# A change to a kernel

A Trainium2 kernel in Tile. Each change is traced through the code before it is run; then its result is given, and at the end why.

## The inputs

From the reference program:

~~~python
D_MODEL = 2048
BATCH = 1
SEQ = 256
DEPTH = 1
EPS = 1e-6
BLOCK = 128
NEG_INF = -1e30
MLA_HEADS = 8
MLA_NOPE = 128
MLA_ROPE = 64
MLA_V = 128
MLA_Q_RANK = 512
MLA_KV_RANK = 256
MLA_QK = MLA_NOPE + MLA_ROPE
ROPE_THETA = 10000.0
SWA_HEADS = 16
SWA_KV_HEADS = 2
SWA_HD = 64
SWA_GROUP = SWA_HEADS // SWA_KV_HEADS
WINDOW = 128
N_BUCKETS = 32
MAX_DISTANCE = 128
PEER_HEADS = 8
PEER_NKEYS = 128
PEER_N = PEER_NKEYS * PEER_NKEYS
PEER_DQ = 256
PEER_TOPK = 16
PEER_CHUNK = 64
MLA_OUT = MLA_HEADS * MLA_V
SWA_OUT = SWA_HEADS * SWA_HD
MIX_WIDTH = MLA_OUT + SWA_OUT
IN_SPLITS = (MLA_Q_RANK, MLA_KV_RANK, MLA_ROPE, SWA_HEADS * SWA_HD, SWA_KV_HEADS * SWA_HD, SWA_KV_HEADS * SWA_HD)
IN_COLS = sum(IN_SPLITS)
GRID_W = 64
DA_HEADS = 4
DA_HEAD_DIM = 128
DA_WIDTH = DA_HEADS * 2 * DA_HEAD_DIM
Q_BLOCK = 128
NA_HEADS = 8
NA_HEAD_DIM = 128
NA_WIDTH = NA_HEADS * NA_HEAD_DIM
NA_KH_MAX = 8
NA_KW = 16
D_FF = 4 * D_MODEL
N_BRANCHES = 2
IN_COLS_2 = sum(IN_SPLITS_2)
def setup_inputs(seed=0):
    out = dict(first_inputs(seed))
    for name, value in second_inputs(seed + 1).items():
        if name != "x":
            out[name + "_2"] = value
    return out
def setup_inputs(seed=0):
    import zlib
    import numpy as np
    out = dict(_drawn_inputs(seed))
    spreads = {}
    factors = {'swa_sinks': 2.759, 'lam_k1_2': 64.0, 'na_rpb_2': 4.796, 'lam_k2_2': 3.724}
    for name, (base, spread) in spreads.items():
        noise = np.random.default_rng([zlib.crc32(name.encode()), seed]).standard_normal(out[name].shape)
        drawn = base * np.exp(spread * noise) if base else spread * noise
        out[name] = __import__('jax').numpy.asarray(drawn.astype(out[name].dtype))
    for name, factor in factors.items():
        out[name] = (out[name] * factor).astype(out[name].dtype)
    return out
~~~

## The kernel

This version passes the check below. Parts that the changes do not touch are left out, as marked.

~~~python
from contextlib import ExitStack
import numpy as np
import concourse.bass as bass
import concourse.tile as tile
from concourse import mybir
F32 = mybir.dt.float32
F32R = mybir.dt.float32r
BF16 = mybir.dt.bfloat16
I32 = mybir.dt.int32
U32 = mybir.dt.uint32
AF = mybir.ActivationFunctionType
ALU = mybir.AluOpType
AX = mybir.AxisListType
PSUM = bass.MemoryType.PSUM
DRAM = bass.MemoryType.DRAM
P = 128
S = 256
D = 2048
EPS = 1e-6
NEG = -1e30
NBLK = 128
N0 = 64
NPARK = 36
TPB = 4
W_IN_COLS = [(1856, 256), (832, 512), (1344, 512), (512, 320), (0, 512)]
# ... lines 26 to 37 stand in the diff
    0x3dcccccd, 0x3d99940e, 0x3d6655c3, 0x3d2cba15, 0x3d0186e2, 0x3cc24350, 0x3c91ad39, 0x3c5a7bf1,
    0x3c23d70a, 0x3bf5b9b0, 0x3bb8449c, 0x3b8a2e77, 0x3b4f3e37, 0x3b1b690d, 0x3ae91528, 0x3aaec98e,
    0x3a83126f, 0x3a44948c, 0x3a136a16, 0x39dd1726, 0x39a5cb5f, 0x3978a814, 0x393a7753, 0x390bd472,
], np.uint32).view(np.float32)
INV_FREQ_2 = np.array([
    0x3f800000, 0x3f5dafd7, 0x3f3ff911, 0x3f263de0, 0x3f0ff59a, 0x3ef953cf, 0x3ed7e89b, 0x3ebaf81b,
    0x3ea1e89b, 0x3e8c3504, 0x3e72d423, 0x3e5247ed, 0x3e361887, 0x3e1db040, 0x3e088d77, 0x3dec7fd6,
# ... lines 45 to 50 left out
], np.uint32).view(np.float32)
PACK = {}
def _pack_columns():
    c = 0
    for name, n in [("g1", 16), ("gqa", 4), ("gkva", 2), ("gout", 16), ("g2", 16), ("gpre", 16), ("gmlp", 16),
# ... lines 56 to 61 left out
class HL:
    def __init__(self, his, los, per):
        self.his, self.los, self.per = his, los, per
    def hi(self, k):
        return self.his[k // self.per][:, k % self.per, :]
    def lo(self, k):
        return self.los[k // self.per][:, k % self.per, :]
    def from_k(self, n):
        return HL(self.his[n // self.per:], self.los[n // self.per:], self.per)
class Net:
# ... lines 72 to 77 left out
    def col(self, name, k=0, n=1):
        c = PACK[name][0] + k
        return self.pack[:, c:c + n]
    def unit(self, src, n):
        nc = self.nc
        raw = self.stream.tile([P, 1024], F32, name="raw")
        nc.sync.dma_start(raw[:, :n], src)
        hi = self.stream.tile([P, 1024], F32R, name="hi")
        nc.scalar.activation(hi[:, :n], raw[:, :n], AF.Copy)
# ... lines 87 to 89 left out
    def bank(self, tag="mm"):
        t = self.psum.tile([P, 512], F32, name=tag, tag=tag, bufs={"mm": 4, "tr": 2, "at": 2}[tag])
        return t
    def linear(self, x, nk, src, widths, evac, base=0, k0=0, ktot=None, lat0=0, fill=None):
        mm = self.nc.tensor.matmul
        ktot = ktot or nk
        off = base
        for c, n in enumerate(widths):
            ps = [self.bank(), self.bank()]
            for j in range(nk // 2):
                o = off + (k0 // 2 + j) * P * 2 * n
                hi, lo = self.unit(src[o:o + P * 2 * n].rearrange("(p f) -> p f", p=P), 2 * n)
                for kk in range(2):
                    k = 2 * j + kk
                    wh, wl = hi[:, kk * n:(kk + 1) * n], lo[:, kk * n:(kk + 1) * n]
                    for t in range(2):
                        o = ps[t][:, :n]
                        sh = x.hi(lat0 + k)[:, t * P:(t + 1) * P]
                        sl = x.lo(lat0 + k)[:, t * P:(t + 1) * P]
                        mm(o, sh, wh, start=(k == 0), stop=False)
                        mm(o, sh, wl, start=False, stop=False)
                        mm(o, sl, wh, start=False, stop=(k == nk - 1))
                if fill is not None:
                    fill(c * (nk // 2) + j)
            off += P * ktot * n
            for t in range(2):
                evac(c, t, ps[t][:, :n])
    def split_t(self, src, ks, x, gain=None, tag="tr"):
        nc = self.nc
        ks = list(ks)
        for i in range(0, len(ks), 2):
            tr = self.bank(tag)
            for j, k in enumerate(ks[i:i + 2]):
                for t in range(2):
                    nc.tensor.transpose(tr[:, j * 256 + t * P:j * 256 + (t + 1) * P], src(t, k), self.ident)
            for j, k in enumerate(ks[i:i + 2]):
                v = tr[:, j * 256:(j + 1) * 256]
                if gain is None:
                    nc.scalar.activation(x.hi(k), v, AF.Copy)
                    nc.vector.tensor_tensor(x.lo(k), v, x.hi(k).bitcast(F32), op=ALU.subtract)
                else:
                    g = gain(k)
                    nc.scalar.activation(x.hi(k), v, AF.Copy, scale=g)
                    nc.vector.scalar_tensor_tensor(x.lo(k), v, g, x.hi(k).bitcast(F32),
# ... lines 134 to 143 stand in the diff
        jv = j[:, :n]
        if len(src.shape) == 3:
            jv = jv.rearrange("p (a b) -> p a b", a=src.shape[1])
        self.nc.scalar.activation(jv, src, AF.Square, accum_out=out)
    def bcast(self, pool, src, n, name):
        t = pool.tile([P, n], F32, name=name)
        self.nc.gpsimd.dma_start(t, bass.AP(tensor=src.tensor, offset=src.offset, ap=[[0, P], [1, n]]))
        return t
    def run(self):
        nc, tc, ctx, a = self.nc, self.tc, self.ctx, self.a
        self.const = ctx.enter_context(tc.tile_pool(name="const", bufs=1, reuse_waits="tile"))
        self.junk = ctx.enter_context(tc.tile_pool(name="junkp", bufs=1, reuse_waits="tile"))
        self.stream = ctx.enter_context(tc.tile_pool(name="stream", bufs=3, reuse_waits="tile"))
        self.psum = ctx.enter_context(tc.tile_pool(name="ps", bufs=1, space=PSUM))
        self.dram = ctx.enter_context(tc.tile_pool(name="dr", bufs=1, space=DRAM))
        const = self.const
        self.pack = const.tile([P, PACK_W], F32, name="pack")
        self.mhalf = const.tile([P, 32], F32, name="mhalf")
        nc.vector.memset(self.mhalf, -0.5)
        ip = const.tile([P, P], F32, name="ip")
        nc.gpsimd.iota(ip, pattern=[[1, P]], base=0, channel_multiplier=-1, allow_small_or_imprecise_dtypes=True)
        self.ident = const.tile([P, P], F32, name="ident")
        nc.vector.tensor_scalar(self.ident, ip, 0.0, None, op0=ALU.is_equal)
        self.iota = const.tile([P, P], F32, name="iota")
        nc.gpsimd.iota(self.iota, pattern=[[1, P]], base=0, channel_multiplier=0,
                       allow_small_or_imprecise_dtypes=True)
        self.hD = self.dram.tile([2, P, D], F32, name="hD")
        self.h2D = self.dram.tile([2, P, D], F32, name="h2D")
        self.xp_stack = ExitStack()
        self.xp = self.xp_stack.enter_context(tc.tile_pool(name="xtp", bufs=1, side="right", reuse_waits="tile"))
        self.block1()
        self.peer_blocks()
        self.block2()
    def load_rows(self, dst, src):
        for hf in range(2):
            for t in range(2):
                self.nc.gpsimd.dma_start(dst[:, t, hf * 1024:(hf + 1) * 1024], src[t][:, hf * 1024:(hf + 1) * 1024])
    def xt_tiles(self, pool, **kw):
        his, los = [], []
        for i in range(2):
            hi = pool.tile([P, 8, S], F32R, name=f"xh{i}", **kw)
            his.append(hi)
            lo = pool.tile([P, 8, S], F32R, name=f"xl{i}", **kw)
            los.append(lo)
        return HL(his, los, 8)
    def rope_tables(self, pool, posf):
        nc = self.nc
        ang = pool.tile([P, 2, 32], F32, name="ang")
        for t in range(2):
            nc.vector.tensor_scalar(ang[:, t], self.col("invf", 0, 32), posf[:, t:t + 1], None, op0=ALU.mult)
        magic = 12582912.0
        k = pool.tile([P, 2, 32], F32, name="rk")
        nc.vector.tensor_scalar(k, ang, float(1.0 / (2.0 * np.pi)), magic, op0=ALU.mult, op1=ALU.add)
        nc.vector.tensor_scalar(k, k, magic, None, op0=ALU.subtract)
        c1 = np.float32(6.28125)
        c2 = np.uint32(np.float32(2.0 * np.pi - float(c1)).view(np.uint32) & np.uint32(0xFFFFF000)).view(np.float32)
        c3 = np.float32(2.0 * np.pi - float(c1) - float(c2))
        r = pool.tile([P, 2, 32], F32, name="rr")
        nc.vector.scalar_tensor_tensor(r, k, -float(c1), ang, op0=ALU.mult, op1=ALU.add)
        nc.vector.scalar_tensor_tensor(r, k, -float(c2), r, op0=ALU.mult, op1=ALU.add)
# ... lines 204 to 208 left out
        nc.scalar.activation(sh, r, AF.Sin, scale=0.5)
# ... lines 210 to 215 left out
    def t5_bias(self, pool, s8, posf, prow):
        nc = self.nc
        w = s8("t5w", [P, 7, P])
        n, acc, posrow, prev = w[:, 0:2], w[:, 2:4], w[:, 4:6].rearrange("p a b -> p (a b)"), w[:, 6]
# ... lines 220 to 229 left out
        nc.vector.tensor_scalar(acc, n, 16.0, None, op0=ALU.min)
# ... lines 231 to 252 left out
        for pc in range(4):
            both = s8("t5oh", [P, 2, 16 * P], BF16)
# ... lines 255 to 263 left out
        def look(g, pc):
            for u in range(2):
# ... lines 266 to 272 left out
                nc.vector.tensor_reduce(bm[c0 // P][:, :, c0 % P:c0 % P + 8],
                                        ps[:, :384].rearrange("p (c r h) -> p h c r", c=8, r=3, h=16),
                                        axis=AX.X, op=ALU.add)
        def mask(b):
# ... lines 277 to 280 left out
            for i, w in enumerate(wide):
                src = bm[1][:, 8 * i:8 * i + 8]
                nc.gpsimd.affine_select(w[:, :, 0:P], src, pattern=[[0, 8], [1, P]],
                                        compare_op=ALU.is_gt, fill=NEG, base=0, channel_multiplier=-1)
                nc.gpsimd.affine_select(w[:, :, P:2 * P], src, pattern=[[0, 8], [-1, P]],
                                        compare_op=ALU.is_ge, fill=NEG, base=0, channel_multiplier=1)
        steps = [(look, g, pc) for g in range(2) for pc in range(4)] + [(mask, 0)]
        steps += [(look, g, pc) for g in range(2, 4) for pc in range(4)] + [(mask, 1)]
        return bm[0], wide, steps
    def rope_apply(self, pool, out, x, t1, t2, heads, half):
# ... lines 291 to 293 left out
        x1, x2 = x[:, :, 0:half], x[:, :, half:2 * half]
        b = lambda ap: ap[:, None, :].to_broadcast([P, heads, half])
        nc.vector.tensor_tensor(out[:, :, 0:half], x1, b(t1[0]), op=ALU.mult)
        nc.vector.tensor_tensor(tmp[:, :, 0:half], x2, b(t2[0]), op=ALU.mult)
        nc.vector.tensor_tensor(out[:, :, half:2 * half], x2, b(t1[1]), op=ALU.mult)
        nc.vector.tensor_tensor(tmp[:, :, half:2 * half], x1, b(t2[1]), op=ALU.mult)
        nc.vector.tensor_tensor(out[:, :, 0:half], out[:, :, 0:half], tmp[:, :, 0:half], op=ALU.subtract)
        nc.vector.tensor_tensor(out[:, :, half:2 * half], out[:, :, half:2 * half], tmp[:, :, half:2 * half],
                                op=ALU.add)
    def block1(self):
# ... lines 304 to 306 left out
        with ExitStack() as c1:
            bp = c1.enter_context(tc.tile_pool(name="b1", bufs=1, reuse_waits="tile"))
            wk = c1.enter_context(tc.tile_pool(name="b1w", bufs=2, reuse_waits="tile"))
            ar = c1.enter_context(tc.tile_pool(name="ar", bufs=1, reuse_waits="tile"))
            def s8(name, shape, dt=F32):
                t = ar.tile(shape, dt, name=name, tag="s8", bufs=SLOTS)
                return t
            def x8(name, shape, tag):
# ... lines 315 to 318 left out
            for t in range(2):
                r = s8(f"xr{t}", [P, D])
                xr.append(r)
# ... lines 322 to 330 left out
            self.split_t(lambda t, k: xr[t][:, k * P:(k + 1) * P], range(16), x, lambda k: self.col("g1", k))
            ss1 = bp.tile([P, 2, 4], F32, name="ss1")
            for t in range(2):
                for c in range(4):
                    self.sumsq(ss1[:, t, c:c + 1], xr[t][:, c * 512:(c + 1) * 512], 512)
            ss1s = bp.tile([P, 2], F32, name="ss1s")
            nc.vector.tensor_reduce(ss1s, ss1, axis=AX.X, op=ALU.add)
            r1 = self.rstd(bp, ss1s, 2, D, "r1")
            qlat = bp.tile([P, 2, 512], F32, name="qlat")
            kvl = bp.tile([P, 2, 320], F32, name="kvl")
            kvs = bp.tile([P, 2, 256], F32, name="kvs")
            qs = s8("qs", [P, 2, 1024])
            def ev_in(c, t, ps):
                dst = [kvs[:, t], qs[:, t, 0:512], qs[:, t, 512:1024], kvl[:, t], qlat[:, t]][c]
                nc.scalar.activation(dst, ps, AF.Copy, scale=r1[:, t:t + 1])
# ... lines 346 to 362 stand in the diff
            self.tri = bp.tile([P, 2 * P], F32, name="tri")
            nc.vector.memset(self.tri, 0.0)
            nc.gpsimd.affine_select(self.tri[:, P:2 * P], self.tri[:, P:2 * P], pattern=[[-1, P]],
# ... lines 366 to 421 stand in the diff
                ss = bp.tile([P, 2, 2], F32, name="ssg" + nm)
                for t in range(2):
                    for c in range(2):
                        self.sumsq(ss[:, t, c:c + 1], o[:, t, c * 512:(c + 1) * 512], 512)
                sg = bp.tile([P, 2], F32, name="sg" + nm)
                nc.vector.tensor_reduce(sg, ss, axis=AX.X, op=ALU.add)
                r = self.rstd(bp, sg, 2, 1024, "rg" + nm)
                for t in range(2):
                    nc.vector.tensor_scalar(o[:, t], o[:, t], r[:, t:t + 1], None, op0=ALU.mult)
                m = HL([s8("mh" + nm, [P, 8, S], F32R)], [s8("ml" + nm, [P, 8, S], F32R)], 8)
                self.split_t(lambda t, k: o[:, t, k * P:(k + 1) * P], range(8), m, lambda k: self.col("gout", k0 + k))
                return m
            def ev_o1(c, t, ps):
                hv = hr[t][:, c * 512:(c + 1) * 512]
                nc.vector.tensor_tensor(hv, ps, hv, op=ALU.add)
            def ev_o2(c, t, ps):
                hv = hr[t][:, c * 512:(c + 1) * 512]
                nc.vector.tensor_tensor(hv, ps, hv, op=ALU.add)
                self.sumsq(self.ss2[:, t, c:c + 1], hv, 512)
                nc.gpsimd.dma_start(self.hD[t][:, c * 512:(c + 1) * 512], hv)
                if t == 1:
                    self.split_t(lambda t, k: hr[t][:, k * P:(k + 1) * P], range(4 * c, 4 * c + 4), self.hx,
                                 lambda k: self.col("g2", k))
            m = group(osw, "s", 8)
            for t in range(2):
# ... lines 447 to 455 stand in the diff
            self.hx = self.xt_tiles(self.xp)
            self.ss2 = self.const.tile([P, 2, 4], F32, name="ss2")
            self.linear(m, 8, a["w_out"], [512] * 4, ev_o2, k0=0, ktot=16)
    def mla_tables(self, bp, posf):
        nc, a = self.nc, self.a
        cos, sin = self.rope_tables(bp, posf)
        gq = self.bcast(bp, a["mla_q_gain"], 192, "gq")
        gk = self.bcast(bp, a["mla_k_gain"], 192, "gk")
        gqk = bp.tile([P, 1], F32, name="gqk")
        nc.vector.tensor_tensor(gqk, self.col("gq_n"), self.col("gk_n"), op=ALU.mult)
        tabs = {}
        for nm, g in (("q", gq), ("k", gk)):
            tt = bp.tile([P, 2, 4, 32], F32, name="rt" + nm)
            for t in range(2):
                g1, g2 = g[:, 128:160], g[:, 160:192]
                nc.gpsimd.tensor_tensor(tt[:, t, 0], g1, cos[:, t], op=ALU.mult)
                nc.gpsimd.tensor_tensor(tt[:, t, 1], g2, cos[:, t], op=ALU.mult)
                nc.gpsimd.tensor_tensor(tt[:, t, 2], g2, sin[:, t], op=ALU.mult)
# ... lines 474 to 489 stand in the diff
        qsT = s8("qsT", [P, 8, S])
# ... lines 491 to 524 stand in the diff
            kn = P * (b + 1)
            hb = 512 // kn
            if "z" not in acc:
                acc["z"] = wk.tile([P, 8], F32, name="z")
            z = acc["z"]
            ps = self.bank("tr")
            for i, hh in enumerate(h0 + j for j in gr):
                hf = slice(64 * (hh % 2), 64 * (hh % 2) + 64)
                nc.tensor.matmul(ps[:, i * kn:(i + 1) * kn], qsT[hf, hh // 2, b * P:(b + 1) * P],
                                 ksT[hf, hh // 8, 0:kn], start=True, stop=True)
            sb = wk.tile([P, 512], F32, name="sb", bufs=SB)
            sv = sb.rearrange("p (a b) -> p a b", a=hb)
            if b == 0:
                bv = bias0[:, h0 + gr.start:h0 + gr.stop:2]
            else:
                bv = bias1[h0 // 8][:, gr.start:gr.stop:2]
            nc.vector.scalar_tensor_tensor(sv, ps.rearrange("p (a b) -> p a b", a=hb), 0.125, bv,
                                           op0=ALU.mult, op1=ALU.add)
            sm = wk.tile([P, 3, 8], F32, name="sm", bufs=3)
            mx, nm, es = sm[:, 0, :hb], sm[:, 1, :hb], sm[:, 2, :hb]
            nc.vector.tensor_reduce(mx, sv, axis=AX.X, op=ALU.max)
            sl = sink[:, h0 + gr.start:h0 + gr.stop:2]
# ... lines 547 to 550 left out
            for i, j in enumerate(gr):
                nc.scalar.activation(sb[:, i * kn:(i + 1) * kn], sb[:, i * kn:(i + 1) * kn], AF.Exp,
                                     bias=nm[:, i:i + 1], accum_out=z[:, j:j + 1])
            zv = z[:, gr.start:gr.stop:2]
            nc.vector.tensor_tensor(zv, zv, es, op=ALU.add)
            return sb
        def turn(it, sb):
            return self.p_transpose(wk, sb, 4)
        def values(it, pT):
            b, h0, gr, acc, last = it
            if "po" not in acc:
                acc["po"] = self.bank("at")
            po, z = acc["po"], acc["z"]
            for i, j in enumerate(gr):
                for kb in range(b + 1):
                    nc.tensor.matmul(po[:, j * 64:(j + 1) * 64],
                                     pT[:, (i * (b + 1) + kb) * P:(i * (b + 1) + kb + 1) * P],
                                     kvs[:, kb, 128 + (h0 // 8) * 64:128 + (h0 // 8) * 64 + 64],
                                     start=(kb == 0), stop=(kb == b))
            if last:
                nc.vector.reciprocal(z, z)
# ... lines 572 to 584 stand in the diff
        knT = x8("knT", [P, 8, S], "xl0")
        peT = x8("peT", [P, 2, 4, S], "xh1")
        qpT, kpT = peT[:, 0], peT[:, 1]
        sq_r, pes = [], []
        for t in range(2):
            pes.append(s8(f"pe{t}", [P, 2, 8, 64]))
        tq, tk = tabs["q"], tabs["k"]
        def kprep(t):
            kt = kv[t]
            kpe = kvl[:, t, None, 256:320]
            ssk = wk.tile([P, 8], F32, name="ssk")
            sq2 = s8("sq2", [P, 8, 128])
            nc.gpsimd.tensor_tensor(sq2, kt[:, :, 0:128], kt[:, :, 0:128], op=ALU.mult)
            nc.vector.tensor_reduce(ssk, sq2, axis=AX.X, op=ALU.add)
            sspe = wk.tile([P, 1], F32, name="sspe")
            self.sumsq(sspe, kvl[:, t, 256:320], 64)
            nc.vector.tensor_scalar(ssk, ssk, sspe[:, 0:1], None, op0=ALU.add)
            rk = self.rstd(wk, ssk, 8, 192, "rkk")
            kpr = wk.tile([P, 1, 64], F32, name="kpr")
            self.rope_apply(wk, kpr, kpe, (tk[:, t, 0], tk[:, t, 1]), (tk[:, t, 2], tk[:, t, 3]), 1, 32)
            nc.gpsimd.tensor_tensor(pes[t][:, 1], kpr.to_broadcast([P, 8, 64]),
                                    rk[:, :, None].to_broadcast([P, 8, 64]), op=ALU.mult)
            nc.gpsimd.tensor_tensor(kt[:, :, 0:128], kt[:, :, 0:128], rk[:, :, None].to_broadcast([P, 8, 128]),
                                    op=ALU.mult)
        def qprep(t):
            qt = q[t]
            ssq = wk.tile([P, 8], F32, name="ssq")
            sq = s8("sq", [P, 8, 192])
            nc.gpsimd.tensor_tensor(sq, qt, qt, op=ALU.mult)
            nc.vector.tensor_reduce(ssq, sq, axis=AX.X, op=ALU.add)
            rq = self.rstd(wk, ssq, 8, 192, "rq")
            sc = bp.tile([P, 8], F32, name=f"scq{t}")
            nc.vector.tensor_scalar(sc, rq, float(192 ** -0.5), None, op0=ALU.mult)
            sq_r.append(sc)
            self.rope_apply(wk, pes[t][:, 0], qt[:, :, 128:192], (tq[:, t, 0], tq[:, t, 1]),
                            (tq[:, t, 2], tq[:, t, 3]), 8, 32)
        def turn_q(t, i):
            tr = self.bank("tr")
            for j in range(4):
                nc.tensor.transpose(tr[:, j * P:(j + 1) * P], q[t][:, i + j, 0:128], self.ident)
            nc.scalar.activation(qnT[:, i:i + 4, t * P:(t + 1) * P], tr.rearrange("p (a b) -> p a b", a=4), AF.Copy,
                                 scale=gqk[:, 0:1])
        def turn_k(t, i):
            tr = self.bank("tr")
            for j in range(4):
                nc.tensor.transpose(tr[:, j * P:(j + 1) * P], kv[t][:, i + j, 0:128], self.ident)
            nc.scalar.activation(knT[:, i:i + 4, t * P:(t + 1) * P], tr.rearrange("p (a b) -> p a b", a=4), AF.Copy)
        def turn_pe(t, w):
            tr = self.bank("tr")
            for j in range(4):
# ... lines 635 to 659 stand in the diff
            kn = P * (b + 1)
            hb = 512 // kn
            sc = sq_r[b]
            if "z" not in acc:
                acc["z"] = wk.tile([P, 8], F32, name="z")
            z = acc["z"]
            ps = self.bank("tr")
            for i, hh in enumerate(gr):
# ... lines 668 to 672 left out
            sb = wk.tile([P, 512], F32, name="sb", bufs=SB)
            sv = sb.rearrange("p (a b) -> p a b", a=hb)
            nc.vector.tensor_tensor(sv, ps.rearrange("p (a b) -> p a b", a=hb),
                                    self.tri[:, None, 2 * P - kn:2 * P].to_broadcast([P, hb, kn]), op=ALU.add)
            sm = wk.tile([P, 3, 8], F32, name="sm", bufs=3)
            mx, nm = sm[:, 0, :hb], sm[:, 1, :hb]
            nc.vector.tensor_reduce(mx, sv, axis=AX.X, op=ALU.max)
            nc.vector.scalar_tensor_tensor(nm, mx, -1.0, sc[:, gr.start:gr.stop:2], op0=ALU.mult, op1=ALU.mult)
            for i, j in enumerate(gr):
                nc.scalar.activation(sb[:, i * kn:(i + 1) * kn], sb[:, i * kn:(i + 1) * kn], AF.Exp,
                                     bias=nm[:, i:i + 1], scale=sc[:, j:j + 1], accum_out=z[:, j:j + 1])
            return sb
        def turn(it, sb):
            return self.p_transpose(wk, sb, 4)
        def values(it, pT):
            b, gr, acc, last = it
            if "po" not in acc:
                acc["po"] = [self.bank("at"), self.bank("at")]
            po, z = acc["po"], acc["z"]
            for i, j in enumerate(gr):
                for kb in range(b + 1):
                    nc.tensor.matmul(po[j // 4][:, (j % 4) * P:(j % 4 + 1) * P],
                                     pT[:, (i * (b + 1) + kb) * P:(i * (b + 1) + kb + 1) * P],
                                     kv[kb][:, j, 128:256], start=(kb == 0), stop=(kb == b))
            if last:
                nc.vector.reciprocal(z, z)
                for i in range(2):
                    nc.vector.tensor_tensor(
                        oml[:, b, i * 512:(i + 1) * 512].rearrange("p (h d) -> p h d", d=128),
                        po[i].rearrange("p (h d) -> p h d", d=128),
                        z[:, 4 * i:4 * i + 4, None].to_broadcast([P, 4, 128]), op=ALU.mult)
        for b in range(2):
# ... lines 705 to 711 stand in the diff
        for i in range(n):
            nc.tensor.transpose(tr[:, i * P:(i + 1) * P], sb[:, i * P:(i + 1) * P], self.ident)
        pT = pool.tile([P, 512], F32, name="pT", tag=tag, bufs=6 if tag == "w5" else 2)
        nc.vector.tensor_copy(pT[:, :n * P], tr[:, :n * P])
        return pT
    def stat_block(self, x, src, out, nunit=2, fill=None):
        mm = self.nc.tensor.matmul
        nk = 8 * nunit
        for u in range(nunit):
            hi, lo = self.unit(src[u], 1024)
            for kk in range(8):
                k = 8 * u + kk
                wh, wl = hi[:, kk * P:(kk + 1) * P], lo[:, kk * P:(kk + 1) * P]
                mm(out, wh, x.hi(k), start=(k == 0), stop=False)
                mm(out, wh, x.lo(k), start=False, stop=False)
                mm(out, wl, x.hi(k), start=False, stop=(k == nk - 1))
                if fill is not None and k % 4 == 3:
                    fill(k // 4)
# ... lines 730 to 738 left out
    def peer_blocks(self):
        nc, tc, a = self.nc, self.tc, self.a
        with ExitStack() as c1:
# ... lines 742 to 748 left out
            with tc.tile_pool(name="rt", bufs=1, reuse_waits="tile") as rt:
# ... lines 750 to 758 left out
            with tc.tile_pool(name="gw", bufs=4, reuse_waits="tile") as gw:
                done = 0
                def onehots():
                    res = []
                    for tk in range(done, done + TPB):
# ... lines 764 to 768 left out
                        res.append((o2, o1))
# ... lines 770 to 782 left out
                for blk in range(NPARK, NBLK):
                    ps = self.bank()
                    if done < S:
                        gps = self.bank("at")
                        oh = onehots()
                        def fill(i):
                            nc.tensor.matmul(gps[:, i * P:(i + 1) * P], oh[i][0], oh[i][1], start=True, stop=True)
# ... lines 790 to 801 left out
            with tc.tile_pool(name="vb", bufs=2, reuse_waits="tile") as vb:
# ... lines 803 to 805 left out
    def rows_block(self, src, wh, wl, y, first, last):
        mm = self.nc.tensor.matmul
        units = []
        def half(hf, ts):
# ... lines 810 to 832 left out
        nc.vector.tensor_tensor(wl, src, wh.bitcast(F32), op=ALU.subtract)
# ... lines 834 to 840 left out
    def renorm(self, rt, r2, x):
        nc = self.nc
        tr = self.bank("tr")
# ... lines 844 to 856 left out
    def route(self, rt, x, i1T, i2T, gT):
        nc, a = self.nc, self.a
        s2 = rt.tile([P, 2], F32, name="s2")
        nc.vector.tensor_reduce(s2, self.ss2, axis=AX.X, op=ALU.add)
# ... lines 861 to 865 left out
        for cb in range(16):
# ... lines 867 to 883 left out
            if cb % 2 == 1:
                hd = cb // 2
# ... lines 886 to 899 left out
        gs = rt.tile([P, 2, 8, 16], F32, name="gsm")
# ... lines 901 to 905 left out
        nc.vector.tensor_reduce(zs, gsv, axis=AX.X, op=ALU.add)
# ... lines 907 to 909 left out
        for t in range(2):
            for w in range(2):
                for hh in range(0, 8, 2):
# ... lines 913 to 916 left out
                    src = sif[:, t].rearrange("p (h w) k -> p h w k", w=2)[:, hh:hh + 2, w]
# ... lines 918 to 920 left out
        tr = self.bank("tr")
# ... lines 922 to 932 left out
    def block2(self):
        nc, tc, a = self.nc, self.tc, self.a
        sm = self.ctx.enter_context(self.tc.tile_pool(name="b2s", bufs=1, reuse_waits="tile"))
        with ExitStack() as c1:
# ... lines 937 to 945 left out
            mp = c1.enter_context(tc.tile_pool(name="b2m", bufs=1, reuse_waits="tile"))
            mixed = mp.tile([P, 2, D], F32, name="mixed")
# ... lines 948 to 976 left out
        nc.vector.tensor_reduce(sy, ssy, axis=AX.X, op=ALU.add)
# ... lines 978 to 992 left out
        nc.vector.tensor_reduce(sz, ssz, axis=AX.X, op=ALU.add)
# ... lines 994 to 1032 left out
    def mix_in(self, c2, sm, sg, oax, onx):
# ... lines 1034 to 1051 left out
        nc.vector.tensor_reduce(sx, ssx, axis=AX.X, op=ALU.add)
        rx = self.rstd(sm, sx, 2, D, "rx")
        hp.close()
        bp = c2.enter_context(tc.tile_pool(name="b2", bufs=1, reuse_waits="tile"))
        wk = c2.enter_context(tc.tile_pool(name="b2w", bufs=2, reuse_waits="tile"))
# ... lines 1057 to 1061 left out
        ps = self.bank("at")
# ... lines 1063 to 1078 left out
        dst = [qaT, qaT, kaT, kaT, va, va, qnT, qnT, knT, knT, vn, vn]
        def ev(c, t, ps):
# ... lines 1081 to 1092 left out
            src = raw
            if c < 4:
                src = wk.tile([P, 4, P], F32, name="ro", tag="w5", bufs=6)
# ... lines 1096 to 1103 left out
            tr = self.bank("tr")
# ... lines 1105 to 1118 left out
        for hd in range(4):
# ... lines 1120 to 1150 left out
        on = {}
        for h0 in range(0, 8, 2):
# ... lines 1153 to 1176 left out
                o = wk.tile([P, 256], F32, name="on", tag="oo", bufs=3)
# ... lines 1178 to 1192 left out
def _na_bias(rpb):
    gw, kw, rows, khm = 64, 16, 4, 8
    col = np.arange(gw)
# ... lines 1196 to 1205 left out
def layout(i):
# ... lines 1207 to 1216 left out
    kp = lambda v: v.reshape(-1, P).T
# ... lines 1218 to 1267 left out
~~~

## The check

Each version is built for the chip and then run in the instruction-level simulator with its race detector on. The run must end, and the outputs must be finite and agree with the reference within bounds. A version can fail by a data race, a semaphore race, a deadlock, NaN or inf, wrong values, a read of memory that it has not written, or a refusal by the build. The simulator fills memory that was never written with NaN and refuses most reads of bytes that still belong to an earlier tile. Tile gives a tile its slot at its first write; tiles of one tag take their slots in the order in which the code first writes them, while other ready work may be reordered; a deadlock over slots is found when the kernel is built.

## Change 1, to the kernel above

~~~diff
--- before.py
+++ after.py
@@ -26,12 +26,15 @@
 W_IN_CHUNKS = [n for _, n in W_IN_COLS]
 SLOTS = 12
 T5_FROM = 10
-GAP1 = 2
-GAP2 = 0
+T5_STEP = 0.67
+PREP_A, TURN_A, PREP_B, TURN_B = 17, 20, 25, 28
+SWA_G = (22, 1.5, 31, 1.5)
+LAGS = (2, 3)
+KV_SPLIT, Q_SPLIT = 36, 41
+KPREP, KTURN = (44, 45), (47, 48)
+QPREP, QTURN = (50, 51), (52, 56)
+MLA_G = (54, 1, 58, 1)
 SB = 5
-LAG = 1
-KV_AT = 12
-Q_AT = 2
 T5_STEPS = [19, 21, 24, 27, 31, 35, 40, 46, 52, 59, 67, 77, 87, 99, 113]
 INV_FREQ_1 = np.array([
     0x3f800000, 0x3f3ff911, 0x3f0ff59a, 0x3ed7e89b, 0x3ea1e89b, 0x3e72d424, 0x3e361887, 0x3e088d77,
@@ -134,10 +137,14 @@
                                                    op0=ALU.mult, op1=ALU.subtract)
     def rstd(self, pool, ss, n, width, name):
         nc = self.nc
-        m = pool.tile([P, n], F32, name=name + "_m")
+        dims = list(n) if isinstance(n, tuple) else [n]
+        m = pool.tile([P] + dims, F32, name=name + "_m")
         nc.vector.tensor_scalar(m, ss, 1.0 / width, EPS, op0=ALU.mult, op1=ALU.add)
-        r = pool.tile([P, n], F32, name=name)
-        nc.gpsimd.tensor_tensor(r, m, self.mhalf[:, :n], op=ALU.pow)
+        r = pool.tile([P] + dims, F32, name=name)
+        half = self.mhalf[:, :int(np.prod(dims))]
+        if len(dims) == 2:
+            half = half.rearrange("p (a b) -> p a b", a=dims[0])
+        nc.gpsimd.tensor_tensor(r, m, half, op=ALU.pow)
         return r
     def sumsq(self, out, src, n):
         j = self.junk.tile([P, 512], BF16, name="junk")
@@ -346,17 +353,9 @@
             posf = bp.tile([P, 2], F32, name="posf")
             nc.vector.tensor_copy(posf, posi)
             bias0, bias1, steps = self.t5_bias(bp, s8, posf, prow)
-            def drive(gen, start=0, pace=lambda u: 1):
-                def fill(u):
-                    if u >= start:
-                        for _ in range(pace(u)):
-                            next(gen, None)
-                return fill
-            def t5_steps():
-                for f, *args in steps:
-                    f(*args)
-                    yield
-            t5 = t5_steps()
+            self.units, self.plan = 0, []
+            for i, (f, *args) in enumerate(steps):
+                self.at(T5_FROM + i * T5_STEP, f, *args)
             sink = self.bcast(bp, a["swa_sinks"], 16, "sink")
             gs = bp.tile([P, 1], F32, name="gs")
             nc.vector.tensor_tensor(gs, self.col("gsq"), self.col("gsk"), op=ALU.mult)
@@ -366,56 +365,38 @@
                                     compare_op=ALU.is_ge, fill=NEG, base=0, channel_multiplier=1)
             tabs, gqk = self.mla_tables(bp, posf)
             hr = []
-            self.linear(x, 16, a["w_in"], W_IN_CHUNKS[:3], ev_in, fill=drive(t5, T5_FROM, lambda u: 1 + u % 2))
-            def mixed():
-                yield from t5
-                yield from swa
-            swa = self.swa(bp, wk, s8, qs, kvs, gs, sink, bias0, bias1)
-            mid = mixed()
+            self.swa(bp, wk, s8, qs, kvs, gs, sink, bias0, bias1)
             ssa = bp.tile([P, 4], F32, name="ssa")
-            lat = HL([s8("lh", [P, 6, S], F32R)], [s8("ll", [P, 6, S], F32R)], 6)
-            def with_split(at, pace, *args):
-                def fill(u):
-                    for _ in range(pace(u)):
-                        next(mid, None)
-                    if u == at:
-                        self.split_t(*args, tag="at")
-                return fill
-            self.linear(x, 16, a["w_in"], W_IN_CHUNKS[3:], lambda c, t, ps: ev_in(c + 3, t, ps),
-                        base=D * sum(W_IN_CHUNKS[:3]),
-                        fill=with_split(KV_AT, lambda u: 1, lambda t, k: kvl[:, t, (k - 4) * P:(k - 3) * P], range(4, 6),
-                                        lat, lambda k: self.col("gkva", k - 4)))
-            for t in range(2):
-                self.sumsq(ssa[:, 2 + t:3 + t], kvl[:, t, 0:256], 256)
-            rkva = self.rstd(bp, ssa[:, 2:4], 2, 256, "rkva")
-            for t in range(2):
-                self.sumsq(ssa[:, t:t + 1], qlat[:, t], 512)
-            rqa = self.rstd(bp, ssa[:, 0:2], 2, 512, "rqa")
-            q = [s8(f"q{t}", [P, 8, 192]) for t in range(2)]
-            kv = [s8(f"kv{t}", [P, 8, 256]) for t in range(2)]
+            lat, q, kv, rk, osw_m = [], [], [], [], []
+            def kv_split():
+                lat.append(HL([s8("lh", [P, 6, S], F32R)], [s8("ll", [P, 6, S], F32R)], 6))
+                self.split_t(lambda t, k: kvl[:, t, (k - 4) * P:(k - 3) * P], range(4, 6), lat[0],
+                             lambda k: self.col("gkva", k - 4), tag="mm")
+                for t in range(2):
+                    self.sumsq(ssa[:, 2 + t:3 + t], kvl[:, t, 0:256], 256)
+                rk.append(self.rstd(bp, ssa[:, 2:4], 2, 256, "rkva"))
+            def q_split():
+                self.split_t(lambda t, k: qlat[:, t, k * P:(k + 1) * P], range(4), lat[0],
+                             lambda k: self.col("gqa", k), tag="mm")
+                for t in range(2):
+                    self.sumsq(ssa[:, t:t + 1], qlat[:, t], 512)
+                rk.append(self.rstd(bp, ssa[:, 0:2], 2, 512, "rqa"))
+            self.at(KV_SPLIT, kv_split)
+            self.at(Q_SPLIT, q_split)
+            self.linear(x, 16, a["w_in"], W_IN_CHUNKS, ev_in, fill=self.tick)
+            for t in range(2):
+                kv.append(s8(f"kv{t}", [P, 8, 256]))
+            for t in range(2):
+                q.append(s8(f"q{t}", [P, 8, 192]))
             def ev_q(c, t, ps):
                 nc.scalar.activation(q[t].rearrange("p h d -> p (h d)")[:, c * 512:(c + 1) * 512], ps, AF.Copy,
-                                     scale=rqa[:, t:t + 1])
+                                     scale=rk[1][:, t:t + 1])
             def ev_kv(c, t, ps):
                 nc.scalar.activation(kv[t].rearrange("p h d -> p (h d)")[:, c * 512:(c + 1) * 512], ps, AF.Copy,
-                                     scale=rkva[:, t:t + 1])
-            self.linear(lat, 2, a["w_kv_b"], [512] * 4, ev_kv, lat0=4,
-                        fill=with_split(Q_AT, lambda u: 1, lambda t, k: qlat[:, t, k * P:(k + 1) * P], range(4), lat,
-                                        lambda k: self.col("gqa", k)))
-            mla = self.mla(bp, wk, s8, x8, q, kv, kvl, tabs, gqk)
-            def kpart():
-                for r in mla:
-                    if r == "q":
-                        return
-                    yield
-            def both():
-                yield from mid
-                yield from kp
-            kp = kpart()
-            rest = both()
-            self.linear(lat, 4, a["w_q_b"], [512] * 3, ev_q, fill=drive(rest))
-            for _ in rest:
-                pass
+                                     scale=rk[0][:, t:t + 1])
+            self.linear(lat[0], 2, a["w_kv_b"], [512] * 4, ev_kv, lat0=4, fill=self.tick)
+            self.mla(bp, wk, s8, x8, q, kv, kvl, tabs, gqk)
+            self.linear(lat[0], 4, a["w_q_b"], [512] * 3, ev_q, fill=self.tick)
             osw = self.osw
             self.dump("osw", osw)
             def group(o, nm, k0):
@@ -447,9 +428,8 @@
                 r = s8(f"hr{t}", [P, D])
                 hr.append(r)
                 nc.gpsimd.dma_start(r, xrows[t])
-            self.linear(m, 8, a["w_out"], [512] * 4, ev_o1, k0=8, ktot=16, fill=drive(mla))
-            for _ in mla:
-                pass
+            self.linear(m, 8, a["w_out"], [512] * 4, ev_o1, k0=8, ktot=16, fill=self.tick)
+            self.flush(1000)
             oml = self.oml
             self.dump("oml", oml)
             m = group(oml, "m", 0)
@@ -474,16 +454,23 @@
                 nc.gpsimd.tensor_tensor(tt[:, t, 3], g1, sin[:, t], op=ALU.mult)
             tabs[nm] = tt
         return tabs, gqk
-    @staticmethod
-    def staged(items, stages):
-        n = len(stages)
-        state = [None] * len(items)
-        for i in range(len(items) + n - 1):
-            for j in range(n):
-                if 0 <= i - j < len(items):
-                    if stages[j]:
-                        state[i - j] = stages[j](items[i - j], state[i - j])
-            yield
+    def at(self, unit, step, *args):
+        self.plan.append((unit, len(self.plan), step, args))
+    def flush(self, unit):
+        due = sorted(p for p in self.plan if p[0] < unit)
+        self.plan = [p for p in self.plan if p[0] >= unit]
+        for _, _, step, args in due:
+            step(*args)
+    def tick(self, _):
+        self.units += 1
+        self.flush(self.units)
+    def staged(self, items, start, step, stages):
+        state = {}
+        def run(i, f):
+            state[i] = f(items[i], state.get(i))
+        for i in range(len(items)):
+            for lag, f in stages:
+                self.at(start + i * step + lag, run, i, f)
     def swa(self, bp, wk, s8, qs, kvs, gs, sink, bias0, bias1):
         nc = self.nc
         hd = lambda ap: ap.rearrange("p (h d) -> p h d", d=64)
@@ -491,34 +478,51 @@
         ksT = bp.tile([P, 2, S], F32, name="ksT")
         sss = bp.tile([P, 2, 18], F32, name="sss")
         kd = bp.tile([P, 2, 2, 2, 64], F32, name="kd")
-        for t in range(2):
-            for src, n, o in ((kvs[:, t, 0:128], 2, 16), (qs[:, t, 0:512], 8, 0), (qs[:, t, 512:1024], 8, 8)):
-                sq = wk.tile([P, 512], F32, name="sb", bufs=SB)
-                nc.scalar.activation(sq[:, :64 * n], src, AF.Square)
-                nc.vector.tensor_reduce(sss[:, t, o:o + n], hd(sq[:, :64 * n]), axis=AX.X, op=ALU.add)
-            rs = self.rstd(wk, sss[:, t], 18, 64, "rs")
-            nc.vector.tensor_tensor(hd(qs[:, t]), hd(qs[:, t]), rs[:, 0:16, None].to_broadcast([P, 16, 64]),
-                                    op=ALU.mult)
-            for kvh in range(2):
-                nc.vector.tensor_scalar(kd[:, t, kvh],
-                                        kvs[:, t, None, kvh * 64:(kvh + 1) * 64].to_broadcast([P, 2, 64]),
-                                        rs[:, 16 + kvh:17 + kvh], None, op0=ALU.mult)
-        yield
-        yield
-        for t in range(2):
-            for i in range(0, 8, 4):
+        def squares(src, n, dst):
+            sq = wk.tile([P, 512], F32, name="sb", bufs=SB)
+            nc.scalar.activation(sq[:, :64 * n], src, AF.Square)
+            nc.vector.tensor_reduce(dst, hd(sq[:, :64 * n]), axis=AX.X, op=ALU.add)
+        def scale_q(half, rs):
+            for t in range(2):
+                qv = hd(qs[:, t, half * 512:(half + 1) * 512])
+                nc.vector.tensor_tensor(qv, qv, rs[:, t, 0:8, None].to_broadcast([P, 8, 64]), op=ALU.mult)
+        def turn_q(half):
+            for t in range(2):
                 tr = self.bank("tr")
                 for j in range(4):
-                    nc.tensor.transpose(tr[:, j * P:(j + 1) * P], qs[:, t, (i + j) * P:(i + j + 1) * P], self.ident)
-                nc.scalar.activation(qsT[:, i:i + 4, t * P:(t + 1) * P],
+                    o = half * 512 + j * P
+                    nc.tensor.transpose(tr[:, j * P:(j + 1) * P], qs[:, t, o:o + P], self.ident)
+                nc.scalar.activation(qsT[:, 4 * half:4 * half + 4, t * P:(t + 1) * P],
                                      tr.rearrange("p (a b) -> p a b", a=4), AF.Copy, scale=gs[:, 0:1])
+        def prep_a():
+            for t in range(2):
+                squares(kvs[:, t, 0:128], 2, sss[:, t, 8:10])
+                squares(qs[:, t, 0:512], 8, sss[:, t, 0:8])
+            ra = self.rstd(wk, sss[:, :, 0:10], (2, 10), 64, "rsa")
+            scale_q(0, ra)
+            for t in range(2):
+                for kvh in range(2):
+                    nc.vector.tensor_scalar(kd[:, t, kvh],
+                                            kvs[:, t, None, kvh * 64:(kvh + 1) * 64].to_broadcast([P, 2, 64]),
+                                            ra[:, t, 8 + kvh:9 + kvh], None, op0=ALU.mult)
+        def turn_a():
+            turn_q(0)
             tr = self.bank("tr")
-            for kvh in range(2):
-                nc.tensor.transpose(tr[:, kvh * P:(kvh + 1) * P], kd[:, t, kvh].rearrange("p a b -> p (a b)"),
-                                    self.ident)
-            nc.scalar.activation(ksT[:, :, t * P:(t + 1) * P], tr[:, :256].rearrange("p (a b) -> p a b", a=2),
-                                 AF.Copy)
-            yield
+            for t in range(2):
+                for kvh in range(2):
+                    nc.tensor.transpose(tr[:, (2 * kvh + t) * P:(2 * kvh + t + 1) * P],
+                                        kd[:, t, kvh].rearrange("p a b -> p (a b)"), self.ident)
+            nc.scalar.activation(ksT.rearrange("p a b -> p (a b)"), tr, AF.Copy)
+        def prep_b():
+            for t in range(2):
+                squares(qs[:, t, 512:1024], 8, sss[:, t, 10:18])
+            scale_q(1, self.rstd(wk, sss[:, :, 10:18], (2, 8), 64, "rsb"))
+        def turn_b():
+            turn_q(1)
+        self.at(PREP_A, prep_a)
+        self.at(TURN_A, turn_a)
+        self.at(PREP_B, prep_b)
+        self.at(TURN_B, turn_b)
         self.osw = osw = s8("osw", [P, 2, 1024])
         def scores(it, _):
             b, h0, gr, acc, _last = it
@@ -572,13 +576,14 @@
                 nc.vector.tensor_tensor(hd(osw[:, b, h0 * 64:(h0 + 8) * 64]), hd(po),
                                         z[:, :, None].to_broadcast([P, 8, 64]), op=ALU.mult)
         items = []
-        for b in range(2):
-            hb = 512 // (P * (b + 1))
-            for h0 in range(0, 16, 8):
+        for h0 in range(0, 16, 8):
+            for b in range(2):
+                hb = 512 // (P * (b + 1))
                 acc = {}
                 groups = [range(g + par, g + 2 * hb, 2) for g in range(0, 8, 2 * hb) for par in range(2)]
                 items += [(b, h0, gr, acc, gr is groups[-1]) for gr in groups]
-        yield from self.staged(items, [scores] + [None] * LAG + [turn, values])
+        self.staged(items[:6], SWA_G[0], SWA_G[1], [(0, scores), (LAGS[0], turn), (LAGS[1], values)])
+        self.staged(items[6:], SWA_G[2], SWA_G[3], [(0, scores), (LAGS[0], turn), (LAGS[1], values)])
     def mla(self, bp, wk, s8, x8, q, kv, kvl, tabs, gqk):
         nc = self.nc
         qnT = x8("qnT", [P, 8, S], "xh0")
@@ -635,25 +640,19 @@
                 nc.tensor.transpose(tr[:, j * P:(j + 1) * P],
                                     pes[t][:, w, 2 * j:2 * j + 2].rearrange("p a b -> p (a b)"), self.ident)
             nc.scalar.activation(peT[:, w, :, t * P:(t + 1) * P], tr.rearrange("p (a b) -> p a b", a=4), AF.Copy)
-        for t in range(2):
-            kprep(t)
-            yield
-        yield
-        for t in range(2):
+        def turns_k(t):
             turn_k(t, 0)
             turn_k(t, 4)
             turn_pe(t, 1)
-            yield
-        yield "q"
-        for t in range(2):
-            qprep(t)
+        def turns_q(t):
             turn_q(t, 0)
             turn_q(t, 4)
-            yield
-        turn_pe(0, 0)
-        yield
-        turn_pe(1, 0)
-        yield
+            turn_pe(t, 0)
+        for t in range(2):
+            self.at(KPREP[t], kprep, t)
+            self.at(KTURN[t], turns_k, t)
+            self.at(QPREP[t], qprep, t)
+            self.at(QTURN[t], turns_q, t)
         self.oml = oml = s8("oml", [P, 2, 1024])
         def scores(it, _):
             b, gr, acc, _last = it
@@ -705,7 +704,8 @@
             hb = 512 // (P * (b + 1))
             acc = {}
             groups = [range(g + par, g + 2 * hb, 2) for g in range(0, 8, 2 * hb) for par in range(2)]
-            yield from self.staged([(b, gr, acc, gr is groups[-1]) for gr in groups], [scores] + [None] * LAG + [turn, values])
+            self.staged([(b, gr, acc, gr is groups[-1]) for gr in groups], MLA_G[2 * b], MLA_G[2 * b + 1],
+                        [(0, scores), (LAGS[0], turn), (LAGS[1], values)])
     def p_transpose(self, pool, sb, n, tag="pT"):
         nc = self.nc
         tr = self.bank("tr")
~~~

### Trace

1. Hunks in order.
 - Constants: `GAP1`, `GAP2`, `LAG`, `KV_AT`, `Q_AT` go; unit numbers such as `PREP_A`, `SWA_G` and `MLA_G` come.
 - `rstd`: `n` may be a tuple; `mhalf` is reshaped.
 - `block1`: generators give way to `self.at` / `self.tick`; one `linear` covers all five `w_in` chunks; `kv_split` and `q_split` move from tag "at" to "mm".
 - `staged`: becomes a planner, with `at`, `flush`, `tick`.
 - `swa`: preparation splits into halves a and b; `sss` columns are renumbered; the item order becomes h0 outer, b inner.
 - `mla`: `kprep`, `turns_k`, `qprep`, `turns_q` are scheduled by unit.
 - Touched tags: s8 (12 slots), "mm" 4, "tr" 2, "at" 2, `sb` 5, `pT` 2, `z` 2. No semaphore is written by hand.

2. Clock. `tick` does `self.units += 1` and then flushes `p[0] < unit`, so a step at unit u (integer) runs in tick u+1.
 - `w_in`: 5 chunks × 16/2 = 40 ticks, 1..40. Evacuations follow ticks 8 (`kvs`), 16 (`qs` low), 24 (`qs` high), 32 (`kvl`), 40 (`qlat`).
 - `w_kv_b`: nk=2, one tick per chunk, 41..44.
 - `w_q_b`: 3×2, ticks 45..50.
 - `w_out` first pass: 4×4, ticks 51..66.

3. Can the planner's sort compare functions? Tuples are `(unit, len(self.plan), step, args)`, and `len` falls after a flush, so indices may repeat. The t5, swa and split entries are all added before tick 1, hence unique. `mla` adds after tick 44; the latest older entries are 41 (`Q_SPLIT`) and 41.5 (last swa values), both flushed by tick 42. The plan is empty then, and the new indices start at 0. No tie reaches `step`. No step calls `tick` or `flush`, so `flush` is not re-entered.

4. Are producers coded before readers in swa?
 - `prep_a`, tick 18, reads `kvs` and `qs[:, t, 0:512]`, evacuated after ticks 8 and 16.
 - `turn_a` runs in tick 21.
 - `prep_b`, tick 26, reads `qs[:, t, 512:1024]`, evacuated after tick 24. `turn_b` runs in tick 29.
 - t5 has 18 steps: 8 looks, mask 0, 8 looks, mask 1. The last is at 10+17×0.67 = 21.39, tick 22.
 - The first scores are at 22, tick 23, heads 0..7: `qsT` blocks 0..3, written by `turn_q(0)` for both t.
 - The second half starts at 31, heads 8..15, blocks 4..7, written at unit 28.
 Every read follows its write in code, so Tile places the waits.

5. Index check. `sss[:, t, 8:10]` holds the two key sums, `0:8` the low queries, `10:18` the high ones. `rstd` on `sss[:, :, 0:10]` makes [P,2,10] and needs 20 columns of `mhalf`, which has 32; half b needs 16. `ra[:, t, 8 + kvh:9 + kvh]` is the key factor, [P,1]. `scale_q` broadcasts `rs[:, t, 0:8, None]` over 64, matching `qv` [P,8,64]. The pow stays on GpSimd with SBUF operands, so the no-PSUM rule is respected. For `turn_a`, flat `ksT` has kvh·256+t·128, which equals `(2 * kvh + t) * P`; four blocks fill all 512 columns, and every one is written before the copy.

6. Item split. b=0: hb=4, 2 groups; b=1: hb=2, 4 groups; thus 6 items per h0, and `items[:6]` is exactly h0=0. Starts: 22, 23.5, ..., 29.5; values end at 32.5. The second set is 31 to 38.5, values to 41.5, tick 42. `group(osw, ...)` comes after tick 50, so all four `osw` quadrants exist.

7. Small rings. Each item runs scores at +0, turn at +2, values at +3.
 - `pT`: live from +2 to +3; with step 1 item i's values and item i+1's turn share a unit, and the lower index puts values first. Two slots suffice.
 - `sb`: two or three items plus the transient squares; at unit 25 `prep_b` has a lower index than the items' entries, and only item 1's `sb` is then held. Five suffice.
 - `z`: spans 22–26.5, 25–32.5, 31–35.5, 34–41.5; never three at once. MLA: 54–58 and from 58, where the value step has the lower index.
 - "at": swa's `po` spans 25–26.5, 28–32.5, 34–35.5, 37–41.5, one bank each; MLA takes two for b=0 until 58 and two for b=1 from 61.

8. "mm" with the moved splits. In tick 37, chunk 4 holds two banks and `kv_split` takes one freed by chunk 3's evacuation, coded earlier. In tick 42, `w_kv_b` chunk 1 holds two and `q_split` takes two; chunk 0's were read by `ev_kv` after tick 41. Does `ev_kv` need something later? It needs `rk[0]`, made in tick 37, and slots for `kv`. Total 4 of 4, no cycle.

9. Latents. `lat` elements 4 and 5 are written in tick 37 and read from 41; elements 0..3 are written in tick 42 from `qlat` (evacuated after 40) and read from 45. `rk[1]` exists before `ev_q`.

10. s8 slots: could a first write wait on a release coded later?
 - Unit 20: `qsT` comes while looks 15 and 16 remain: four `t5oh`, `qs`, `qsT`, and at most two bias maps make 8; two `wide` would make 10. Lines 231 to 252, which may hold more, are left out.
 - Tick 37: one wide, `qsT`, `osw`, `lh`, `ll` = 5; then `kv0`, `kv1` = 7 at most, as `qs` ended at unit 28.
 - Ticks 45–50: `osw`, `lh`, `ll`, two `kv`, two `pe`, two `q`, one `sq2` = 10.
 - After the group: two each of `kv`, `q`, `pe`, `hr`, plus `mhs`, `mls` = 10; `sq` makes 11. `oml`, tick 59, comes after `sq`, the two `q` and the two `pe` are gone: 7.
 All within 12.

11. MLA order. `kprep` at 44 and 45 (ticks 45, 46) follows `ev_kv`, complete after 44. `turns_k` at 47 and 48 follows. `qprep` at 50 and 51 (ticks 51, 52) follows `ev_q`, complete after tick 50. `turns_q(0)` is at 52 and scores b=0 at 54, needing only t=0 queries and keys 0:128. `turns_q(1)` is at 56, b=1 scores at 58. `sq_r` has both entries by tick 52, in order t=0, 1. The last values are at 61+3 = 64, tick 65 of 66; `flush(1000)` finds nothing. `qnT`, `knT`, `peT` reuse x's tags, and x's last read is in `w_in`.

12. Other users of the changed names. `staged` with its old generator form could be called in left-out lines of block 2; the printed ones show no such call, nor a use of `GAP1` or `LAG`. Space: `rs` and `rs_m` of 72 bytes become four tiles of 80 and 64, a few hundred bytes over two buffers; the growth is small.

13. PSUM groups. `values` still closes each head's column group (`kb` 0..b) before the next opens, so a cleared zero region does not strip an open sum, as the Trainium skill's PSUM page demands. Interleaved `linear` groups sit in separate "mm" banks from the splits.

14. Forecast. No fault followed from the steps. The riskiest new access is the early first write of `qsT` while t5 still holds slots; `SLOTS = 12` against the 10 counted closes it, with some t5 lines left out. The `q_split` banks at 4 of 4 are closed by `ev_kv` being coded before them. A pass is expected.

Verdict before the run: it passes the check (chance of passing: 80 in 100).

### Result

The version passed the check.

## Why change 1 passed

A near version deadlocked:

~~~text
DeadlockException: Deadlock detected!
Tile sss_337 (needed by I-902, InstTensorReduce from kernel.py::503) is waiting for a slot of tag 'sss' (without tag= or offset=, a tile's tag is its name) of pool 'b1' (bufs=1); all of that tag's slots are held by sss_332.
Tile hi_2327 (needed by I-2328, InstActivation from kernel.py::89) is waiting for a slot of tag 'hi' (without tag= or offset=, a tile's tag is its name) of pool 'stream' (bufs=3); all of that tag's slots are held by hi_2201, hi_2245, hi_2305.
[cut]
~~~

From that version to this one:

~~~diff
--- before.py
+++ after.py
@@ -366,23 +366,4 @@
             tabs, gqk = self.mla_tables(bp, posf)
             hr = []
-            swa = self.swa(bp, wk, s8, qs, kvs, gs, sink, bias0, bias1)
-            def mixed():
-                for i in range(18):
-                    next(t5)
-                    if i >= T5_TWO and i % 2 == 0:
-                        continue
-                    if i == 17:
-                        next(swa)
-                        self.swa_prep[0]()
-                    yield
-                self.swa_prep[1]()
-                yield
-                yield from swa
-            mid = mixed()
-            def fill_in(u):
-                if u >= T5_FROM:
-                    next(mid, None)
-                if u == PREP_A:
-                    self.swa_prep[0]()
             self.swa(bp, wk, s8, qs, kvs, gs, sink, bias0, bias1)
             ssa = bp.tile([P, 4], F32, name="ssa")
~~~

The place most easily broken is `swa`. It no longer yields, so a call runs its body at once and enters its steps in `self.plan`. Its `sss`, in pool `b1` with one slot, is used by two steps far apart: `prep_a` at unit 17 and `prep_b` at unit 25. The line that keeps this right is the single `self.swa(bp, wk, s8, qs, kvs, gs, sink, bias0, bias1)`.

The near version had a further `swa = self.swa(...)` above it, left from the generator form. Two sets of steps were therefore planned, each with its own `sss`. At tick 18 the first `prep_a` writes sss_332 and the second wants sss_337, while the first `prep_b`, which still uses sss_332, is coded eight ticks later. The message says exactly that: sss_337, needed by an InstTensorReduce, waits for the slot of sss_332. The `hi` line shows the weight stream stopped too. Likely the blocked reduce holds work and rings that the first `prep_b` and the later chunks need; the middle of that chain is cut.

With one call, `sss` has one tile and nothing waits for its slot. The rule comes from the message: with `bufs=1`, a second tile of the same tag needs the first released.

The other rings hold by order: `sb`, `z` and `pT` counts stay within 5, 2 and 2.

On a chip. No chip run of this version is shown, and a pass in the simulator leaves that open.

The trace in hindsight. The forecast was right. Steps 2, 4, 7 and 8 carry it: the tick clock, producers coded before readers, and the small rings recounted. Step 5 checked the columns of `sss` but not its single slot, which is where the near version broke; one call to `swa` closes that. Step 10 rests partly on left-out lines of `t5_bias` for what else takes s8 slots; the pass settles that the 12 slots do not deadlock. It also settles step 12's doubt about unseen callers of `staged` in this build and run.

To carry over. When a generator method becomes one that plans its steps at the call, check that each old call site is gone: a second call plans every step twice and asks single-slot tiles such as `sss` for a second slot.
